# A change to a kernel

A Trainium2 kernel in raw Bass. Each change is traced through the code before it is run; then its result is given, and at the end why.

## The inputs

From the reference program:

~~~python
D_MODEL = 1024
BATCH = 1
SEQ = 256
DEPTH = 2
GRID_W = 64
CTX_LEN = 256
HEAD_DIM = 64
A_HEADS = 8
A_KV_HEADS = 2
A_WINDOW = 128
A_BLOCK = 128
B_HEADS = 8
NA_ROWS = 8
NA_COLS = 16
QA_W = A_HEADS * HEAD_DIM
KVA_W = A_KV_HEADS * HEAD_DIM
QKVB_W = B_HEADS * HEAD_DIM
EVEN_SPLITS = (QA_W, QA_W + KVA_W, QA_W + 2 * KVA_W, QA_W + 2 * KVA_W + QKVB_W, QA_W + 2 * KVA_W + 2 * QKVB_W)
EVEN_IN = QA_W + 2 * KVA_W + 3 * QKVB_W
EVEN_OUT = (A_HEADS + B_HEADS) * HEAD_DIM
C_HEADS = 16
C_Q_RANK = 384
C_KV_RANK = 256
C_NOPE = 64
C_ROPE = 32
C_V = 64
C_IN = C_Q_RANK + C_KV_RANK + C_ROPE
C_OUT = C_HEADS * C_V
Q_BLOCK = 128
D_FF = 4 * D_MODEL
N_EVEN = (DEPTH + 1) // 2
N_ODD = DEPTH // 2
ROPE_THETA = 10000.0
NORM_EPS = 1e-6
NEG_INF = -1e30
DEPTH_2 = 1
EPS = 1e-6
DN_HEADS = 4
DN_DK = 128
DN_DV = 128
DN_KEY = DN_HEADS * DN_DK
DN_VAL = DN_HEADS * DN_DV
DN_CONV = 3
CHUNK = 64
SC_WIDTH = 512
SC_CONV = 3
FN_GROUPS = 4
FN_GROUP_DIM = 128
N_BRANCH = 3
def setup_inputs(seed=0):
    out = dict(first_inputs(seed))
    for name, value in second_inputs(seed + 1).items():
        if name != "x":
            out[name + "_2"] = value
    return out
def setup_inputs(seed=0):
    import zlib
    import numpy as np
    out = dict(_drawn_inputs(seed))
    spreads = {}
    factors = {'norm_mix': 6.616,
     'a_q_norm': 8.0,
     'a_k_norm': 8.0,
     'a_sink': 8.0,
     'b_q_norm': 8.0,
     'b_k_norm': 8.0,
     'b_rpb': 8.0,
     'o_qa_norm': 8.0,
     'o_kva_norm': 6.375,
     'o_qn_nope': 8.0,
     'o_qn_rope': 8.0,
     'o_kn_nope': 8.0,
     'o_kn_rope': 8.0,
     'ctx_2': 52.552,
     'c_ctx_2': 64.0,
     'b_mod_2': 4.518,
     'norm1_g_2': 8.0,
     'dn_a_log_2': 3.57,
     'dn_dt_bias_2': 2.796,
     'dn_onorm_g_2': 200.0,
     'b_gate_2': 22.071,
     'norm2_g_2': 64.0,
     'final_g_2': 28.005,
     'w_fn_out_2': 5.574}
    for name, (base, spread) in spreads.items():
        noise = np.random.default_rng([zlib.crc32(name.encode()), seed]).standard_normal(out[name].shape)
        drawn = base * np.exp(spread * noise) if base else spread * noise
        out[name] = jnp.asarray(drawn.astype(out[name].dtype))
    for name, factor in factors.items():
        out[name] = (out[name] * factor).astype(out[name].dtype)
    return out
~~~

## The kernel

This version passes the check below. Parts that the changes do not touch are left out, as marked.

~~~python
from contextlib import ExitStack
import numpy as np
import concourse.bass as bass
from concourse import mybir
F32 = mybir.dt.float32
F32R = mybir.dt.float32r
ALU = mybir.AluOpType
ACT = mybir.ActivationFunctionType
AX = mybir.AxisListType
P = 128
D = 1024
DC = D // P
LAT = 256
TOK = 512
# ... lines 15 to 17 left out
GRID = 64
HD = 64
EVEN_HEADS = 16
MLA_HEADS = 16
MLA_QK = 96
# ... lines 23 to 26 left out
SIDES = 2
EPS = 1e-6
MASKED = -1e30
LEVELS = [1, 2, 4, 8, 16, 32, 64]
PART = 8
PARTS = 3
MAIN_BANKS = 5
# ... lines 34 to 39 stand in the diff
        out[name] = slice(at, at + n)
        at += n
    return out, at
PARAMS, N_PARAMS = columns(
    [("cond0", 16), ("cond2", 16), ("ada_b0", 96), ("ada_b1", 96), ("ada_b2", 96),
     ("norms0", 32), ("norms1", 32), ("norms2", 32),
     ("gain_even", 13), ("sink", 8),
     ("gain_cq", 3), ("gain_ckv", 2), ("gain_q96", 1), ("gain_kn", 1), ("gain_kr", 1),
# ... lines 48 to 55 stand in the diff
def rope_tables(dims):
    half = dims // 2
    quarter = half // 2
    inv = 10000.0 ** (-np.arange(quarter, dtype=np.float32) / quarter)
    t = np.arange(LAT)
    cos, sin = np.zeros((dims, LAT)), np.zeros((dims, LAT))
    swap = np.zeros((dims, dims))
    for part, pos in enumerate((t // GRID, t % GRID)):
        ang = pos[None, :].astype(np.float32) * inv[:, None].astype(np.float32)
        for second in range(2):
            rows = part * half + second * quarter + np.arange(quarter)
            cos[rows], sin[rows] = np.cos(ang), np.sin(ang)
        a = part * half + np.arange(quarter)
        swap[a, a + quarter] = -1.0
        swap[a + quarter, a] = 1.0
    return cos, sin, swap
def const_arrays():
    i, j = np.arange(P)[:, None], np.arange(P)[None, :]
    shared = np.zeros((P, N_SHARED), np.float32)
    shared[:, SHARED["ident"]] = i == j
    shared[:, SHARED["ones"]] = 1.0
# ... lines 77 to 83 stand in the diff
    scale = HD ** 0.5
    q, k = np.arange(LAT)[:, None], np.arange(LAT)[None, :]
    window = np.where(np.abs(q - k) <= 128, 0.0, MASKED * scale)
    first = np.clip(q % GRID - 8, 0, GRID - 16)
    near = np.where((k % GRID >= first) & (k % GRID < first + 16), 0.0, MASKED * scale)
# ... lines 89 to 98 stand in the diff
    rot = np.zeros((P, MLA_QK))
    rot[64:96, 64:96] = swap.T
    c1[:, C1["rot96"]] = rot
    c2 = np.zeros((P, N_C2), np.float32)
# ... lines 103 to 127 left out
def build(nc, dram, out):
    with ExitStack() as ctx:
# ... lines 130 to 132 left out
        def sem(name):
            if name not in sems:
                sems[name] = ctx.enter_context(nc.semaphore(name))
            return sems[name]
# ... lines 137 to 149 left out
        root = sb("root", 2, TOK)
# ... lines 151 to 159 left out
        eps = shared[:, SHARED["eps"]]
# ... lines 161 to 163 left out
        def k0(name):
            s = C0[name]
            return consts[:, c0_at + s.start:c0_at + s.stop]
        def k1(name):
            s = C1[name]
            return consts[:, c1_at + s.start:c1_at + s.stop]
# ... lines 170 to 185 left out
        qk = take(13, TOK)
        v0 = take(4, 640)
        near = take(8, 2 * LAT)
        prob = [take(TOK) for _ in range(6)]
# ... lines 190 to 192 left out
        q1 = take(MLA_HEADS, LAT)
# ... lines 194 to 196 left out
        ckv = take(2, TOK)
        krope = take(TOK)
        prob1 = [take(TOK) for _ in range(5)]
        probT1 = [take(TOK) for _ in range(4)]
# ... lines 201 to 220 left out
        for name, chunks, width in (("mlp0", 8, TOK), ("mlp1", 16, LAT), ("ffn", FF2 // P, LAT)):
            first = placed[0] + (0 if name == "ffn" else 3 * TOK)
# ... lines 223 to 272 left out
        def filled(eng, tag):
            b, _, n = groups[tag]
            eng.wait_ge(psum_filled[b], n + 1)
        def drained(eng, tag):
            b, n, _ = groups[tag]
            eng.wait_ge(psum_drained[b], n + 1)
        def bank(tag):
            return banks[groups[tag][0]]
        def free(tag):
            return psum_drained[groups[tag][0]]
        def columns512(a):
            return a.rearrange("p a b -> p (a b)").rearrange("p (k c) -> p k c", c=512)
        def even_units():
            units = []
            for c in range(8):
                for t in range(4):
                    for hf in range(2):
# ... lines 290 to 293 left out
                        if t >= 2:
                            bias = None
                        elif a:
                            bias = k0("window")[:, t * LAT:(t + 1) * LAT]
                        else:
                            bias = near[:, 2 * (c - 4) + hf, t * LAT:(t + 1) * LAT]
# ... lines 300 to 317 left out
        ATT = {
            "even": dict(units=even_units(), scale=HD ** -0.5, prob=prob, probT=probT, width=TOK, lag=4),
            "odd": dict(units=odd_units(), scale=MLA_QK ** -0.5, prob=prob1, probT=probT1, width=LAT, lag=4),
        }
        ADA_BATCHES = [(0, 0, 4), (0, 4, 12), (1, 0, 12), (2, 0, 5), (2, 5, 12)]
        ADA_ORDER = [(batch, n, blk) for batch, (n, lo, hi) in enumerate(ADA_BATCHES) for blk in range(lo, hi)]
        ADA_ENDS = [sum(hi - lo for _, lo, hi in ADA_BATCHES[:batch + 1]) for batch in range(len(ADA_BATCHES))]
        ADA_START, ADA_ATT = 4, 25
# ... lines 326 to 344 stand in the diff
                     [("even", c) for c in (0, 1, 2, 3, 12)]),
            "uq": ([q1[0:MLA_QK, i, :] for i in range(MLA_HEADS)], slice(0, MLA_QK), k1("rot96")[0:MLA_QK, :],
                   k1("cos96"), k1("sin96"), rtmp1, [("uq", i) for i in range(MLA_HEADS)]),
            "kr": ([krope[64:96, 0:LAT]], slice(64, 96), k1("rot96")[64:96, 64:96],
                   k1("cos96"), k1("sin96"), rtmp1, [("kr", 0)]),
# ... lines 350 to 355 left out
        def _(pe):
            mm = nc.tensor.matmul
            def open_group(tag, which=None):
                if which is None:
                    g = opened[0]
                    opened[0] += 1
                    b, n = g % MAIN_BANKS, g // MAIN_BANKS
                else:
                    b = SIDE_BANKS + which % 2
                    n = sum(1 for t in groups.values() if t[0] == b)
                groups[tag] = (b, n, n)
                if which is not None:
                    groups[tag] = (b, n, closed[which % 2])
                if n:
                    pe.wait_ge(psum_drained[b], n)
                return banks[b]
            def close(ins, tag):
                if groups[tag][0] >= SIDE_BANKS:
                    closed[groups[tag][0] - SIDE_BANKS] += 1
                ins.then_inc(psum_filled[groups[tag][0]], 1)
# ... lines 376 to 402 left out
            def split_linear(name, blocks, hi, lo, width, tag, before=None, lead=False):
# ... lines 404 to 413 left out
                for blk in blocks:
                    stream.append([name, blk, None])
                    first = m
# ... lines 417 to 452 left out
            def ada_block():
# ... lines 454 to 461 left out
                window = slice(ADA_WIDE - SIDES - row, 2 * ADA_WIDE - SIDES - row)
                for k in range(DC):
                    strip = slice(k % 4 * ADA_WIDE, (k % 4 + 1) * ADA_WIDE)
# ... lines 465 to 476 left out
            def norm(name, width, fill=True):
# ... lines 478 to 480 left out
                mm(b[:, 0:width], ones, sq_sum[:, 0:width], start=True, stop=False)
                if fill:
                    ada_block()
                pe.wait_ge(sem(f"{name}_sq"), DC)
                close(mm(b[:, 0:width], ones, sq[:, (DC - 1) % 2, 0:width], start=False, stop=True), t)
            def mean_of(name, i):
                it = ITEMS[name][i]
                pe.wait_ge(sem(f"{name}_sq"), i + 1)
                t = (name, "mean", i)
# ... lines 490 to 495 stand in the diff
                t = (name, "rot", i)
                b = open_group(t)
                close(mm(b[rows, 0:LAT], swap, acts[i], start=True, stop=True), t)
            def attention(name):
# ... lines 500 to 502 left out
                nprob, nprobT = len(a["prob"]), len(a["probT"])
                for p in range(n + lag + 1):
                    if p < n:
                        pair = [units[2 * p], units[2 * p + 1]]
# ... lines 507 to 570 left out
            items = ITEMS["even"]
            for blk in range(3):
                w = take_block("even_in", blk)
                for mi in range(4):
                    i = blk * 4 + mi
                    product(("even", i), DC, lambda k: w[:, k, mi * P:(mi + 1) * P], lambda k: h[:, k, :],
# ... lines 577 to 595 stand in the diff
            pe.wait_ge(sem("even_roped"), 5)
            pe.wait_ge(sem("near_ready"), 1)
            for t in range(4):
                drained(pe, ("va", t))
                drained(pe, ("vb", t))
            attention("even")
            linear("even_out", lambda k: h[:, k, :], TOK,
                   lambda k: drained(pe, ("even", "o", k)))
# ... lines 604 to 615 left out
            for name, n, width in (("cq", 3, LAT), ("ckv", 2, TOK)):
                t = (name, "ss")
                b = open_group(t, which=n)
                for i in range(n):
                    pe.wait_ge(sem(f"{name}_sq"), i + 1)
# ... lines 621 to 624 left out
            product(("kr", 0), DC, lambda k: w[:, k, P:P + 32], lambda k: h[:, k, :], rows=slice(64, 96))
            release_block(("kr", 0))
            mean_of("kr", 0)
            pe.wait_ge(sem("cq_scaled"), 3)
            for blk in range(2):
                w = take_block("uq", blk)
                for hi in range(8):
                    i = blk * 8 + hi
                    product(("uq", i), 3, lambda k: w[:, k, hi * MLA_QK:(hi + 1) * MLA_QK], lambda k: cq[:, k, :],
# ... lines 634 to 660 stand in the diff
            pe.wait_ge(sem("kr_copied"), MLA_HEADS)
            for i in range(8):
                drained(pe, ("uv", i))
            attention("odd")
# ... lines 665 to 736 left out
            for n in range(8):
# ... lines 738 to 741 left out
                if d == 0:
                    heads(("kk", t), lambda hd: kT[:, hd, t * P:(t + 1) * P], lambda hd: kT[:, hd, t * P:(t + 1) * P],
                          which=0)
# ... lines 745 to 837 left out
        def _(sp):
            def load(dst, src, s):
                sp.dma_start(dst, src).then_inc(sem(s), 16)
# ... lines 841 to 854 left out
        def _(act):
            A = nc.scalar.activation
            def load(dst, src, s):
                act.dma_start(dst, src).then_inc(sem(s), 16)
# ... lines 859 to 865 left out
            def norm(name, width, chunk_ready, shift, presplit=0):
                A(warm[:, :], eps, ACT.Sqrt)
                for c in range(DC):
# ... lines 869 to 873 left out
                    dst = sq[:, c % 2, 0:width] if c else sq_sum[:, 0:width]
                    A(dst, x[:, c, 0:width], ACT.Square).then_inc(sem(f"{name}_sq"), 1)
                t = (name, "ss")
                filled(act, t)
                A(root[:, 0, 0:width], bank(t)[:, 0:width], ACT.Sqrt, bias=eps, scale=1.0 / D).then_inc(free(t), 1)
                if shift is not None:
                    norm_shift(name, width, *shift)
            def norm_shift(name, width, n, at):
                for c in range(DC):
                    for s in range(width // LAT):
                        act.wait_ge(sem(f"{name}_m"), c * (width // LAT) + s + 1)
                        cols = slice(s * LAT, (s + 1) * LAT)
                        ins = A(h[:, c, cols], h[:, c, cols], ACT.Identity, bias=mod[n][:, at + c, s:s + 1])
                    ins.then_inc(sem(f"{name}_h"), 1)
            def ada_copy(batch):
                act.wait_ge(sem("ada_used"), ADA_ENDS[batch])
# ... lines 890 to 895 stand in the diff
                if i >= 2:
                    filled(act, (name, "mean", i - 2))
                A(sq[it["rows"], i % 2, 0:it["w"]], bank(it["tag"])[it["rows"], 0:it["w"]], ACT.Square)\
                    .then_inc(sem(f"{name}_sq"), 1)
            def item_root(name, i):
                it = ITEMS[name][i]
                t = (name, "mean", i)
                filled(act, t)
                if i >= 2:
                    drained(act, ITEMS[name][i - 2]["tag"])
                A(root[it["rows"], i % 2, 0:it["w"]], bank(t)[it["rows"], 0:it["w"]], ACT.Sqrt,
                  bias=eps[it["rows"], :]).then_inc(free(t), 1)
            def copy_out(tag, dst, width=TOK):
                filled(act, tag)
                A(dst, bank(tag)[:, 0:width], ACT.Copy).then_inc(free(tag), 1)
            split = [0]
            def split_until(end):
                while split[0] < end:
# ... lines 914 to 918 left out
                    A(split_part(w_hi, q), raw_part(q), ACT.Copy).then_inc(sem("w_hi_ready"), 1)
# ... lines 920 to 926 left out
            def mlp(name, width, func, end):
# ... lines 928 to 930 left out
                def high(f):
# ... lines 932 to 934 left out
                    A(HID[name][0][:, f % keep, :], relu[name][:, f % 3, 0:width], ACT.Copy).then_inc(sem(f"{name}_hidhi"), 1)
                for step, i in mlp_groups(name):
# ... lines 937 to 944 left out
                    ins.then_inc(free(tag) if name == "ffn" else sem(f"{name}_relu"), 1)
# ... lines 946 to 952 left out
            def attention(name):
# ... lines 954 to 957 left out
                for i in range(n + lag + 1):
                    if name == "even" and i % 2 == 0 and i // 2 - 1 in ada_ended:
                        ada_copy(ada_ended[i // 2 - 1])
                    if i < n:
# ... lines 962 to 966 left out
                        A(a["prob"][i % nprob][:, 0:u["n"]], bank(t)[:, 0:u["n"]], ACT.Exp, bias=stat[:, 1, i:i + 1],
                          scale=a["scale"], accum_out=stat[:, 2, i:i + 1]).then_inc(free(t), 1)
                        if u["sink"] is not None:
                            A(stat[:, 3, i:i + 1], par("sink")[:, u["sink"]:u["sink"] + 1], ACT.Exp,
                              bias=stat[:, 1, i:i + 1]).then_inc(sem("sink_exp"), 1)
                    if lag <= i < n + lag:
# ... lines 973 to 978 left out
                        A(a["probT"][j % nprobT][:, 0:w], bank(t)[:, 0:w], ACT.Copy).then_inc(free(t), 1)
            norm("mix0", TOK, lambda e, c: e.wait_ge(sem("x_in"), 16), None)
            ada_copy(0)
            load(consts[:, 0:N_C0], dram["c0"], "c0_in")
            norm_shift("mix0", TOK, 0, 0)
            for i in range(13):
                if i == 3:
# ... lines 986 to 998 stand in the diff
            norm("mlp0", TOK, lambda e, c: drained(e, ("even_out", c)), None, PARTS)
            split_norm("mlp0", TOK, 0, 24)
            mlp("mlp0", TOK, ACT.Relu, parts_before("mlp_down0"))
# ... lines 1002 to 1004 left out
            for name, n, width, rank in (("cq", 3, LAT, Q_RANK), ("ckv", 2, TOK, KV_RANK)):
                for i in range(n):
# ... lines 1007 to 1009 left out
                    if name == "ckv":
                        filled(act, ("cq", "ss"))
                    A(sq[:, i % 2, 0:width], bank((name, i))[:, 0:width], ACT.Square).then_inc(sem(f"{name}_sq"), 1)
            for at, (name, width, rank) in enumerate((("cq", LAT, Q_RANK), ("ckv", TOK, KV_RANK))):
                t = (name, "ss")
                filled(act, t)
                A(root[:, at, 0:width], bank(t)[:, 0:width], ACT.Sqrt, bias=eps, scale=1.0 / rank).then_inc(free(t), 1)
            item_square("kr", 0)
# ... lines 1018 to 1041 stand in the diff
            norm("mlp1", LAT, lambda e, c: drained(e, ("odd_out", c)), None, PARTS)
            split_norm("mlp1", LAT, 1, 24)
            mlp("mlp1", LAT, ACT.Relu, parts_before("mlp_down1"))
            def mix2_ready(e, c):
# ... lines 1046 to 1049 left out
            A(beta, gsum[:, :, 0:8], ACT.Sigmoid).then_inc(sem("gate_parts"), 1)
            A(dtmp[:, 1], dtmp[:, 1], ACT.Exp, scale=-1.0).then_inc(sem("act_chain"), 1)
            A(decay[:, 0:8], par("a_log"), ACT.Exp).then_inc(sem("gate_parts"), 1)
            act.wait_ge(sem("act_chain"), 1)
            A(dtmp[:, 2], dtmp[:, 1], ACT.Ln, bias=1.0).then_inc(sem("gate_parts"), 1)
            for i in range(12):
                name, dst, width = (("k", kT, TOK), ("v", vT, TOK), ("q", qT, LAT))[i // 4]
                act.wait_ge(sem("conv"), i + 1)
                A(dst[:, i % 4, 0:width], conv[:, i % 3, 0:width], ACT.Silu).then_inc(sem(f"{name}_silu"), 1)
            for i in range(4):
                filled(act, ("z", i))
                A(zs[:, i, :], bank(("z", i))[:, 0:LAT], ACT.Silu).then_inc(free(("z", i)), 1)
            for t in range(4):
                filled(act, ("vt", t))
                A(vtok[t], bank(("vt", t))[:, :].rearrange("p (a b) -> p a b", b=LAT), ACT.Copy).then_inc(free(("vt", t)), 1)
            for i in range(9):
                if i < 8:
# ... lines 1067 to 1071 left out
                    A(sq[:, i % 2, 0:width], src, ACT.Square).then_inc(sem("l2_sq"), 1)
                if i:
# ... lines 1074 to 1078 left out
                    A(root[:, j % 2, 0:width], bank(("l2", j))[:, 0:width], ACT.Sqrt, bias=eps)\
                        .then_inc(free(("l2", j)), 1)
# ... lines 1081 to 1085 left out
            A(eG, G, ACT.Exp).then_inc(sem("G_exp"), 1)
            A(eGL, tG, ACT.Exp).then_inc(sem("G_exp"), 1)
            A(eKD, dtmp[:, 0], ACT.Exp).then_inc(sem("G_exp"), 1)
# ... lines 1089 to 1095 left out
            for t in range(4):
                for d in range(2):
                    n = 2 * t + d
                    act.wait_ge(sem("zA"), n + 1)
                    for hd in range(DN_HEADS):
                        ins = A(zA[:, d, hd * P:(hd + 1) * P], zA[:, d, hd * P:(hd + 1) * P], ACT.Exp,
                                bias=G[:, t, 4 * d + hd:4 * d + hd + 1], scale=-1.0)
                    ins.then_inc(sem("decayA"), 1)
                    if t < 2:
                        act.wait_ge(sem("zB"), n + 1)
                        for hd in range(DN_HEADS):
                            ins = A(zB[:, d, hd * P:(hd + 1) * P], zB[:, d, hd * P:(hd + 1) * P], ACT.Exp,
                                    bias=nG[:, t, 4 * d + hd:4 * d + hd + 1])
# ... lines 1109 to 1129 left out
            for c in range(DC):
                A(gate_hi[:, c, :], h[:, c, 0:LAT], ACT.Copy).then_inc(sem("gate_in_hi"), 1)
            for i in range(24):
                split_until(min(parts_before("gate"), PART_END[("gate", i)] + PARTS))
                filled(act, ("gate", i))
                A(gates[:, i, :], bank(("gate", i))[:, 0:LAT], ACT.Sigmoid, bias=par("b_gate")[:, i:i + 1])\
                    .then_inc(free(("gate", i)), 1)
            for i in range(5):
                if i < 4:
# ... lines 1139 to 1141 left out
                    A(sq[:, i % 2, 0:LAT], onT[:, i, :], ACT.Square).then_inc(sem("on_sq"), 1)
                if i:
# ... lines 1144 to 1146 left out
                    A(root[:, (i - 1) % 2, 0:LAT], bank(("on", i - 1))[:, 0:LAT], ACT.Sqrt, bias=eps, scale=1.0 / P)\
                        .then_inc(free(("on", i - 1)), 1)
# ... lines 1149 to 1157 left out
        def _(dve):
            V = nc.vector
            count = [0]
            def link(ins):
                count[0] += 1
                ins.then_inc(sem("vector_chain"), 1)
                dve.wait_ge(sem("vector_chain"), count[0])
            def ada_bias(batch):
# ... lines 1166 to 1170 left out
                V.tensor_tensor(mod[n][:, at, :].rearrange("p (b m) s -> p b m s", m=4), got,
                                par(f"ada_b{n}").rearrange("p (b m s) -> p b m s", m=4, s=SIDES)[:, lo:hi, :, :], ALU.add)\
                    .then_inc(free(t), 1)
# ... lines 1174 to 1189 left out
            def residual(name, n, at, width, presplit=0):
                for c in range(DC):
# ... lines 1192 to 1194 left out
                    filled(dve, t)
                    for s in range(width // LAT):
                        cols = slice(s * LAT, (s + 1) * LAT)
                        ins = V.scalar_tensor_tensor(out=x[:, c, cols], in0=bank(t)[:, cols],
# ... lines 1199 to 1204 stand in the diff
                r = root[it["rows"], i % 2, 0:it["w"]]
                link(V.reciprocal(r, r))
                for n, (rows, gain, dst) in enumerate(it["outs"]):
                    ins = V.scalar_tensor_tensor(out=dst, in0=bank(it["tag"])[rows, 0:it["w"]], scalar=gain,
                                                 in1=root[rows, i % 2, 0:it["w"]], op0=ALU.mult, op1=ALU.mult)
                    ins.then_inc(sem(f"{name}_part"), 1)
                dve.wait_ge(sem(f"{name}_part"), (i + 1) * len(it["outs"]))
                V.engine_nop().then_inc(sem(f"{name}_scaled"), 1)
                V.engine_nop().then_inc(free(it["tag"]), 1)
            def rope(name, i):
                acts, rows, _, cos, sin, tmp, src = ROPE[name]
                t = (name, "rot", i)
                filled(dve, t)
                if i >= 2:
                    dve.wait_ge(sem(f"{name}_roped"), i - 1)
                V.tensor_tensor(tmp[rows, i % 2, :], bank(t)[rows, 0:LAT], sin[rows, :], ALU.mult)\
                    .then_inc(free(t), 1)
            def attention(name):
# ... lines 1223 to 1226 left out
                for i in range(n + lag + 2):
# ... lines 1228 to 1235 left out
                            ins = V.tensor_scalar(stat[:, 1, i:i + 1], stat[:, 0, i:i + 1], -a["scale"], None, ALU.mult)
                        else:
                            ins = V.tensor_scalar(stat[:, 1, i:i + 1], stat[:, 0, i:i + 1], -a["scale"],
                                                  nsink[:, u["sink"]:u["sink"] + 1], ALU.mult, ALU.min)
# ... lines 1240 to 1251 left out
                    if i >= lag + 2 and units[i - lag - 2]["last"]:
                        c = units[i - lag - 2]["c"]
                        dve.wait_ge(sem(f"{name}_pv"), i - lag - 1)
                        V.tensor_copy(h[:, c, 0:a["width"]], bank((name, "o", c))[:, 0:a["width"]])\
                            .then_inc(free((name, "o", c)), 1)
# ... lines 1257 to 1289 left out
            def mlp(name, width, end, n):
# ... lines 1291 to 1297 left out
                for step, i in mlp_groups(name):
                    if step == "up":
# ... lines 1300 to 1306 left out
                        V.tensor_tensor(relu[name][:, i % 3, 0:width], bank(tb)[:, 0:width], relu[name][:, i % 3, 0:width],
                                        ALU.mult).then_inc(free(tb), 1)
                        drained(dve, tb)
                        V.engine_nop().then_inc(sem(f"{name}_full"), 1)
# ... lines 1311 to 1314 left out
                    else:
# ... lines 1316 to 1323 left out
                        ins.then_inc(free(t), 1)
            nsink = stat[:, 3, 56:64]
            V.memset(cond[:, :, :, :], 0.0).then_inc(sem("cond_zero"), 1)
            dve.wait_ge(sem("consts_in"), 32)
            dve.wait_ge(sem("x_in"), 16)
            norm_root("mix0", TOK)
            ada_bias(0)
# ... lines 1331 to 1339 stand in the diff
                        ins = V.scalar_tensor_tensor(out=near[:, hd, :], in0=near[:, hd, :], scalar=HD ** 0.5,
                                                     in1=k0("near"), op0=ALU.mult, op1=ALU.add)
                    link(ins)
                    V.engine_nop().then_inc(sem("near_ready"), 1)
            for i in range(5):
                rope("even", i)
            attention("even")
# ... lines 1347 to 1354 left out
            for at, (name, n, width, dst) in enumerate((("cq", 3, LAT, cq), ("ckv", 2, TOK, ckv))):
                drained(dve, (name, "ss"))
                link(V.reciprocal(root[:, at, 0:width], root[:, at, 0:width]))
                for i in range(n):
                    t = (name, i)
                    link(V.scalar_tensor_tensor(out=dst[:, i, :], in0=bank(t)[:, 0:width],
                                                scalar=par(f"gain_{name}")[:, i:i + 1], in1=root[:, at, 0:width],
                                                op0=ALU.mult, op1=ALU.mult))
# ... lines 1363 to 1380 stand in the diff
            split_norm("mlp1", LAT, 1, 24)
            mlp("mlp1", LAT, parts_before("mlp_down1"), 1)
            ada_gains(2, 0)
# ... lines 1384 to 1387 left out
            for t in range(4):
                filled(dve, ("ba", t))
                V.tensor_copy(gsum[:, t, :], bank(("ba", t))[:, 0:16]).then_inc(free(("ba", t)), 1)
# ... lines 1391 to 1401 left out
            V.engine_nop().then_inc(sem("g_ready"), 1)
# ... lines 1403 to 1419 left out
            for i in range(12):
# ... lines 1421 to 1427 left out
                V.engine_nop().then_inc(sem("conv"), 1)
                V.engine_nop().then_inc(free(t), 1)
            sc_taps = par("conv_sc").rearrange("p (c t) -> p c t", t=3)
            def short_conv(i):
                filled(dve, ("sx", i))
                drained(dve, ("scc", i))
                V.tensor_tensor(sc_tmp[:, 0, :], bank(("sx", i))[:, 0:LAT], scx[:, i, :], ALU.mult)\
                    .then_inc(free(("sx", i)), 1)
# ... lines 1436 to 1438 left out
            def short_gate(i):
                drained(dve, ("sb", i))
                link(V.tensor_tensor(scx[:, i, :], scx[:, i, :], scb[:, i, :], ALU.mult))
                V.engine_nop().then_inc(sem("sc_ready"), 1)
# ... lines 1443 to 1450 left out
            for t in range(4):
                filled(dve, ("G", t))
                V.tensor_copy(gsum[:, t, :], bank(("G", t))[:, 0:16]).then_inc(free(("G", t)), 1)
# ... lines 1454 to 1458 left out
            V.engine_nop().then_inc(sem("G_parts"), 1)
# ... lines 1460 to 1467 left out
            def spread(m):
                return m.unsqueeze(1).to_broadcast([P, DN_HEADS, P])
            def masked_sums(n):
# ... lines 1471 to 1474 left out
                V.engine_nop().then_inc(sem("zA"), 1)
                if t < 2:
                    link(V.tensor_tensor(by_head(zB[:, d, :]), by_head(bank(tg)[:, :]), spread(k2(f"offT{d}")),
                                         ALU.subtract))
                    V.engine_nop().then_inc(sem("zB"), 1)
                V.engine_nop().then_inc(free(tg), 1)
            def decayed(n):
# ... lines 1482 to 1485 left out
                dst = Amat[:, t, :] if d == 0 else zC
# ... lines 1487 to 1491 left out
                if d:
                    V.engine_nop().then_inc(free(tk), 1)
                    V.tensor_tensor(Amat[:, t, :], Amat[:, t, :], zC, ALU.add).then_inc(sem("A_ready"), 1)
                    dve.wait_ge(sem("A_ready"), t + 1)
                if t < 2:
# ... lines 1497 to 1499 left out
                    if d:
                        V.engine_nop().then_inc(free(tq), 1)
# ... lines 1502 to 1508 left out
            def take_off(n):
                li, t = divmod(n, 4)
                filled(dve, ("tt", li, t))
                V.tensor_tensor(Y[:, t, :], Y[:, t, :], bank(("tt", li, t))[:, :], ALU.subtract)\
                    .then_inc(free(("tt", li, t)), 1)
# ... lines 1514 to 1538 left out
            for s in range(4):
                for d in range(2):
# ... lines 1541 to 1548 left out
                    dst = Xb[d] if s == 0 else BV[d]
# ... lines 1550 to 1553 left out
                    if s == 0:
                        V.engine_nop().then_inc(sem("X_ready"), 1)
                    if s < 3:
# ... lines 1557 to 1559 left out
                        V.engine_nop().then_inc(sem("KD_ready"), 1)
                if s:
                    for d in range(2):
# ... lines 1563 to 1569 left out
                        V.engine_nop().then_inc(free(("ks", d, s)), 1)
                        V.engine_nop().then_inc(sem("X_ready"), 1)
                for d in range(2):
                    t = SCAN[d][s]
                    if t < 2:
# ... lines 1575 to 1580 left out
                        V.engine_nop().then_inc(free(("o1", d, s)), 1)
                for d in range(2):
                    t = SCAN[d][s]
                    if s < 3:
# ... lines 1585 to 1593 left out
                        V.engine_nop().then_inc(free(("S", d, s)), 1)
                    if t < 2:
                        filled(dve, ("o2", d, s))
                        link(V.tensor_tensor(otok[:, t, :], otok[:, t, :], bank(("o2", d, s))[:, :], ALU.add))
                        V.engine_nop().then_inc(free(("o2", d, s)), 1)
            V.engine_nop().then_inc(sem("o_ready"), 1)
            V.engine_nop().then_inc(sem("o_ready"), 1)
            ada_bias(4)
            for t in range(2):
                filled(dve, ("oT", t))
                V.tensor_copy(onT[:, :, t * P:(t + 1) * P], by_head(bank(("oT", t))[:, :])).then_inc(free(("oT", t)), 1)
# ... lines 1605 to 1616 left out
            for at, name in ((8, "sc_out"), (16, "fn_out"), (0, "dn_out")):
                for c in range(DC):
# ... lines 1619 to 1621 left out
                    V.tensor_tensor(gates[:, at + c, :], gates[:, at + c, :], bank(t)[:, 0:LAT], ALU.mult)\
                        .then_inc(free(t), 1)
# ... lines 1624 to 1636 left out
            for c in range(DC):
                V.scalar_tensor_tensor(out=h[:, c, 0:LAT], in0=x[:, c, 0:LAT], scalar=par("final_g")[:, c:c + 1],
                                       in1=root[:, 0, 0:LAT], op0=ALU.mult, op1=ALU.mult).then_inc(sem("result"), 1)
        @block.gpsimd
        def _(pool):
            def rope(name, i):
                acts, rows, _, cos, _, tmp, src = ROPE[name]
                t = (name, "rot", i)
                filled(pool, t)
                pool.wait_ge(sem(f"{name}_scaled"), src[i][1] + 1)
                nc.gpsimd.tensor_tensor(acts[i], acts[i], cos[rows, :], ALU.mult).then_inc(sem(f"{name}_cos"), 1)
                pool.wait_ge(sem(f"{name}_cos"), i + 1)
                drained(pool, t)
                nc.gpsimd.tensor_tensor(acts[i], acts[i], tmp[rows, i % 2, :], ALU.add)\
                    .then_inc(sem(f"{name}_roped"), 1)
                pool.wait_ge(sem(f"{name}_roped"), i + 1)
            def add_squares(name, width):
                for c in range(1, DC - 1):
                    pool.wait_ge(sem(f"{name}_sq"), c + 1)
                    if c > 1:
                        pool.wait_ge(sem(f"{name}_added"), c - 1)
                    nc.gpsimd.tensor_tensor(sq_sum[:, 0:width], sq_sum[:, 0:width], sq[:, c % 2, 0:width], ALU.add)\
                        .then_inc(sem(f"{name}_added"), 1)
            add_squares("mix0", TOK)
            for i in range(5):
# ... lines 1662 to 1671 stand in the diff
                nc.gpsimd.tensor_copy(k1h[64:96, hd, :], krope[64:96, :]).then_inc(sem("kr_copied"), 1)
            add_squares("mlp1", LAT)
            add_squares("mix2", TOK)
            drained(pool, ("vt", 3))
# ... lines 1676 to 1683 left out
            def spread(name, li):
# ... lines 1685 to 1715 left out
def kernel(**inputs):
# ... lines 1717 to 1726 left out
        return np.repeat(column(v), 2, axis=1)
# ... lines 1728 to 1734 left out
        return np.stack([column(u), column(v)], axis=2).reshape(P, -1)
# ... lines 1736 to 1783 left out
    near = a["b_rpb"][0][:, dr, dc].reshape(8, 2, P, LAT).transpose(2, 0, 1, 3).reshape(P, 8, 2 * LAT)
# ... lines 1785 to 1796 left out
~~~

## The check

Each version is built for the chip and then run in the instruction-level simulator with its race detector on. The run must end, and the outputs must be finite and agree with the reference within bounds. A version can fail by a data race, a semaphore race, a deadlock, NaN or inf, wrong values, a read of memory that it has not written, or a refusal by the build. The simulator fills memory that was never written with NaN and refuses most reads of bytes that still belong to an earlier tile. The race detector takes semaphore waits and drains, with what follows from them, as order. Queue order serves between TensorE's matmuls and transposes, except in the row-tile case below; on another engine it does not order a compute instruction's write after an earlier compute instruction's read, whatever the distance. It also counts as data races, when nothing orders them, two engines on one PSUM bank and 32-partition quadrant, reads included; two matmuls from different row tiles of one tiling mode into one bank and quadrant; and two Pool instructions in which different Q7 cores both read or both write the same 16 partitions, the cores being counted from each operand's start partition. A wait on an engine's compute instruction covers its earlier compute instructions. Most reads of SBUF or PSUM bytes last written under another tensor's name are refused, padding included.

## Change 1, to the kernel above

~~~diff
--- before.py
+++ after.py
@@ -34,6 +34,7 @@
 ADA_BANK = 5
 SIDE_BANKS = 6
 ADA_WIDE = 32
+STRIP = 32
 def columns(sizes):
     at, out = 0, {}
     for name, n in sizes:
@@ -48,8 +49,8 @@
      ("conv_qkv", 36), ("conv_sc", 12), ("a_log", 8), ("dt_bias", 8), ("onorm", 1),
      ("b_gate", 24), ("final_g", 8)])
 SHARED, N_SHARED = columns([("ident", P), ("ones", P), ("eps", 1), ("fold", ADA_WIDE)])
-C0, N_C0 = columns([("pair", P), ("rot", P), ("cos", LAT), ("sin", LAT), ("window", 2 * LAT), ("near", 2 * LAT)])
-C1, N_C1 = columns([("pair", P), ("mean96", MLA_QK), ("rot96", MLA_QK), ("cos96", LAT), ("sin96", LAT)])
+C0, N_C0 = columns([("avg", STRIP), ("spread", P), ("rot", P), ("cos", LAT), ("sin", LAT), ("window", 2 * LAT), ("near", 2 * LAT)])
+C1, N_C1 = columns([("avg", STRIP), ("spread", P), ("avg96", STRIP), ("spread96", MLA_QK), ("mean_kr", STRIP), ("rot96", MLA_QK), ("cos96", LAT), ("sin96", LAT)])
 C2, N_C2 = columns([("until0", P), ("until1", P), ("off0", P), ("off1", P), ("offT0", P), ("offT1", P),
                     ("between", P * len(LEVELS)), ("within", P * len(LEVELS)),
                     ("dft_tok", 4 * LAT), ("dft_cos", P), ("dft_nsin", P)])
@@ -77,7 +78,8 @@
     shared[:, SHARED["eps"]] = EPS
     shared[:, SHARED["fold"]] = np.tile(np.eye(ADA_WIDE), (P // ADA_WIDE, 1))
     c0 = np.zeros((P, N_C0), np.float32)
-    c0[:, C0["pair"]] = (i // HD == j // HD) / HD
+    strip, spread = np.arange(STRIP)[None, :], (i % STRIP == j // HD).astype(np.float32)
+    c0[:, C0["avg"]], c0[:, C0["spread"]] = (i // HD == strip) / HD, spread
     cos, sin, swap = rope_tables(HD)
     c0[:, C0["cos"]], c0[:, C0["sin"]] = np.tile(cos, (2, 1)), np.tile(sin, (2, 1))
     c0[:, C0["rot"]] = np.kron(np.eye(2), swap).T
@@ -89,10 +91,11 @@
     for name, m in (("window", window), ("near", near)):
         c0[:, C0[name]] = m.reshape(2, P, LAT).transpose(1, 0, 2).reshape(P, 2 * LAT)
     c1 = np.zeros((P, N_C1), np.float32)
-    c1[:, C1["pair"]] = (i // HD == j // HD) / HD
-    mean = np.zeros((P, MLA_QK))
-    mean[:64, :64], mean[64:96, 64:96] = 1 / 64, 1 / 32
-    c1[:, C1["mean96"]] = mean
+    c1[:, C1["avg"]], c1[:, C1["spread"]] = (i // HD == strip) / HD, spread
+    mean = np.zeros((P, STRIP))
+    mean[:64, 0], mean[64:96, 1] = 1 / 64, 1 / 32
+    c1[:, C1["avg96"]], c1[:, C1["spread96"]] = mean, spread[:, :MLA_QK]
+    c1[:, C1["mean_kr"]] = 1 / 32
     cos, sin, swap = rope_tables(32)
     c1[:64, C1["cos96"]] = 1.0
     c1[64:96, C1["cos96"]], c1[64:96, C1["sin96"]] = cos, sin
@@ -326,19 +329,24 @@
         ada_steps = [5 * j // 4 for j in range(ADA_ATT)]
         ada_ended = {ada_steps[ADA_ENDS[batch] - ADA_START - 1]: batch for batch in (1, 2, 3)}
         def even_items():
-            return [dict(tag=("even", i), rows=slice(0, P), w=TOK, mat=k0("pair"), scale=1.0,
+            return [dict(tag=("even", i), rows=slice(0, P), w=TOK, avg=k0("avg"), spread=k0("spread"),
+                         squares=prob, raw=qk[:, i, :],
                          outs=[(slice(0, P), par("gain_even")[:, i:i + 1], qk[:, i, :])]) for i in range(13)]
         def q_items():
-            return [dict(tag=("uq", i), rows=slice(0, MLA_QK), w=LAT, mat=k1("mean96")[0:MLA_QK, :], scale=1.0,
+            return [dict(tag=("uq", i), rows=slice(0, MLA_QK), w=LAT, avg=k1("avg96")[0:MLA_QK, :], spread=k1("spread96"),
+                         squares=prob1, raw=q1[0:MLA_QK, i, :],
                          outs=[(slice(0, MLA_QK), par("gain_q96")[0:MLA_QK, :], q1[0:MLA_QK, i, :])])
                     for i in range(MLA_HEADS)]
         def k_items():
-            return [dict(tag=("uk", i), rows=slice(0, P), w=TOK, mat=k1("pair"), scale=1.0,
+            raws = probT1 + prob1[4:]
+            return [dict(tag=("uk", i), rows=slice(0, P), w=TOK, avg=k1("avg"), spread=k1("spread"),
+                         squares=prob1, raw=raws[i % RAWS],
                          outs=[(slice(hf * HD, hf * HD + HD), par("gain_kn")[hf * HD:hf * HD + HD, :],
                                 k1h[0:HD, 2 * i + hf, :]) for hf in range(2)]) for i in range(8)]
         def kr_items():
-            return [dict(tag=("kr", 0), rows=slice(64, 96), w=TOK, mat=k1("mean96")[64:96, 64:96], scale=1.0,
+            return [dict(tag=("kr", 0), rows=slice(64, 96), w=TOK, mat=k1("mean_kr")[64:96, :],
                          outs=[(slice(64, 96), par("gain_kr")[64:96, :], krope[64:96, :])])]
+        RAWS = 5
         ITEMS = {"even": even_items(), "uq": q_items(), "uk": k_items(), "kr": kr_items()}
         ROPE = {
             "even": ([qk[:, c, 0:LAT] for c in (0, 1, 2, 3, 12)], slice(0, P), k0("rot"), k0("cos"), k0("sin"), rtmp,
@@ -490,6 +498,23 @@
                 b = open_group(t, which=i)
                 close(mm(b[it["rows"], 0:it["w"]], it["mat"], sq[it["rows"], i % 2, 0:it["w"]],
                          start=True, stop=True), t)
+            def means_of(name, g):
+                items = ITEMS[name][4 * g:4 * g + 4]
+                t = (name, "mean", g)
+                b = open_group(t, which=g)
+                for j, it in enumerate(items):
+                    pe.wait_ge(sem(f"{name}_sq"), 4 * g + j + 1)
+                    ins = mm(b[j * STRIP:(j + 1) * STRIP, 0:it["w"]], it["avg"], it["squares"][j][it["rows"], 0:it["w"]],
+                             start=True, stop=True)
+                close(ins, t)
+            def spread_of(name, g, first=0, count=4):
+                pe.wait_ge(sem(f"{name}_inverse"), g + 1)
+                for i in range(4 * g + first, min(4 * g + first + count, len(ITEMS[name]))):
+                    it, strip = ITEMS[name][i], slice(i % 4 * STRIP, (i % 4 + 1) * STRIP)
+                    t = (name, "spread", i)
+                    b = open_group(t)
+                    close(mm(b[it["rows"], 0:it["w"]], it["spread"][strip, :], root[strip, g % 2, 0:it["w"]],
+                             start=True, stop=True), t)
             def rope(name, i):
                 acts, rows, swap, _, _, _, src = ROPE[name]
                 pe.wait_ge(sem(f"{name}_scaled"), src[i][1] + 1)
@@ -577,19 +602,25 @@
                             before=h_ready("mix0") if i == 0 else None)
                     if mi == 3:
                         release_block(("even", i))
-                    if i:
-                        mean_of("even", i - 1)
+                    if i and i % 4 == 0:
+                        means_of("even", i // 4 - 1)
+                    if i % 4 == 1 and i > 4:
+                        spread_of("even", i // 4 - 1)
             w = take_block("even_in_a", 0)
             product(("even", 12), DC, lambda k: w[:, k, 0:P], lambda k: h[:, k, :])
-            mean_of("even", 11)
+            means_of("even", 2)
             for t in range(4):
                 product(("va", t), DC, lambda k: h[:, k, t * P:(t + 1) * P], lambda k: w[:, k, P:2 * P], width=P)
                 if t == 1:
-                    mean_of("even", 12)
+                    means_of("even", 3)
+                if t == 3:
+                    spread_of("even", 2)
             release_block(("va", 3))
             w = take_block("even_in", 3)
             for t in range(4):
                 product(("vb", t), DC, lambda k: h[:, k, t * P:(t + 1) * P], lambda k: w[:, k, :])
+                if t == 0:
+                    spread_of("even", 3)
                 rope("even", t)
             release_block(("vb", 3))
             rope("even", 4)
@@ -634,27 +665,41 @@
                             rows=slice(0, MLA_QK), width=LAT)
                     if hi == 7:
                         release_block(("uq", i))
-                    if i:
-                        mean_of("uq", i - 1)
-                    if i >= 3:
-                        rope("uq", i - 3)
-            mean_of("uq", 15)
+                    if i and i % 4 == 0:
+                        means_of("uq", i // 4 - 1)
+                    if i >= 7 and i % 4 == 3:
+                        spread_of("uq", i // 4 - 1, 0, 2)
+                    if i >= 8 and i % 4 == 0:
+                        spread_of("uq", i // 4 - 2, 2, 2)
+                    if i >= 9:
+                        rope("uq", i - 9)
             rope("kr", 0)
             w = take_block("ukv", 0)
             pe.wait_ge(sem("ckv_scaled"), 2)
             for i in range(8):
                 product(("uk", i), 2, lambda k: w[:, k, i * P:(i + 1) * P], lambda k: ckv[:, k, :])
-                if i < 3:
-                    rope("uq", 13 + i)
-                if i:
-                    mean_of("uk", i - 1)
+                if i == 0:
+                    means_of("uq", 3)
+                if i == 0:
+                    spread_of("uq", 2, 2, 2)
+                if i in (2, 3):
+                    spread_of("uq", 3, 2 * (i - 2), 2)
+                if i == 4:
+                    means_of("uk", 0)
+                if i >= 6:
+                    spread_of("uk", 0, 2 * (i - 6), 2)
+                rope("uq", 7 + i)
+            rope("uq", 15)
             release_block(("uk", 7))
-            mean_of("uk", 7)
             w = take_block("ukv", 1)
             for t in range(4):
                 for half in range(2):
                     product(("uv", 2 * t + half), 2, lambda k: ckv[:, k, t * P:(t + 1) * P],
                             lambda k: w[:, k, half * 512:(half + 1) * 512])
+                if t == 0:
+                    means_of("uk", 1)
+                if t >= 2:
+                    spread_of("uk", 1, 2 * (t - 2), 2)
             release_block(("uv", 7))
             pe.wait_ge(sem("uq_roped"), MLA_HEADS)
             pe.wait_ge(sem("uk_scaled"), 8)
@@ -890,6 +935,24 @@
                 if batch:
                     filled(act, ("adaT", batch - 1))
                 A(ada_row, banks[ADA_BANK][:, :], ACT.Copy).then_inc(sem("ada_copied"), 1)
+            def group_root(name, g):
+                t = (name, "mean", g)
+                items = ITEMS[name][4 * g:4 * g + 4]
+                rows, w = slice(0, len(items) * STRIP), items[0]["w"]
+                filled(act, t)
+                if g >= 2:
+                    filled(act, (name, "spread", 4 * g - 5))
+                A(root[rows, g % 2, 0:w], bank(t)[rows, 0:w], ACT.Sqrt, bias=eps[rows, :]).then_inc(free(t), 1)
+            def item_raw(name, i):
+                it = ITEMS[name][i]
+                if i % 4 == 0 and i:
+                    group_root(name, i // 4 - 1)
+                filled(act, it["tag"])
+                A(it["squares"][i % 4][it["rows"], 0:it["w"]], bank(it["tag"])[it["rows"], 0:it["w"]], ACT.Square)\
+                    .then_inc(sem(f"{name}_sq"), 1)
+                if name == "uk" and i >= RAWS:
+                    act.wait_ge(sem("uk_scaled"), i - RAWS + 1)
+                A(it["raw"], bank(it["tag"])[it["rows"], 0:it["w"]], ACT.Copy).then_inc(free(it["tag"]), 1)
             def item_square(name, i):
                 it = ITEMS[name][i]
                 filled(act, it["tag"])
@@ -986,13 +1049,11 @@
                     load(near[:, :, :], dram["near"], "near_in")
                 if i == 6:
                     load(consts[:, N_C0:N_C0 + N_C1], dram["c1"], "c1_in")
-                item_square("even", i)
-                if i:
-                    item_root("even", i - 1)
+                item_raw("even", i)
             for t in range(4):
                 copy_out(("va", t), v0[:, t, 512:640], P)
                 if t == 1:
-                    item_root("even", 12)
+                    group_root("even", 3)
             for t in range(4):
                 copy_out(("vb", t), v0[:, t, 0:512])
             attention("even")
@@ -1018,24 +1079,20 @@
             drained(act, ("cq", 2))
             item_root("kr", 0)
             filled(act, ("kr", "mean", 0))
+            drained(act, ("kr", 0))
+            drained(act, ("ckv", 1))
             for i in range(16):
-                item_square("uq", i)
-                if i == 1:
-                    drained(act, ("kr", 0))
-                    drained(act, ("ckv", 1))
-                if i:
-                    item_root("uq", i - 1)
-            item_root("uq", 15)
+                item_raw("uq", i)
             for i in range(8):
                 if i == 0:
-                    filled(act, ("uq", "mean", 15))
-                item_square("uk", i)
-                if i == 1:
-                    drained(act, ("uq", 15))
-                if i:
-                    item_root("uk", i - 1)
-            item_root("uk", 7)
+                    group_root("uq", 3)
+                    filled(act, ("uq", "spread", 11))
+                if i == 4:
+                    filled(act, ("uq", "spread", 15))
+                item_raw("uk", i)
             for i in range(8):
+                if i == 2:
+                    group_root("uk", 1)
                 copy_out(("uv", i), v1[:, i // 2, (i % 2) * 512:(i % 2 + 1) * 512])
             attention("odd")
             act.dma_start(consts[:, 0:N_C2], dram["c2"]).then_inc(sem("c2_in"), 16)
@@ -1199,6 +1256,25 @@
                                                      scalar=mod[n][:, at + c, s:s + 1], in1=x[:, c, cols],
                                                      op0=ALU.mult, op1=ALU.add)
                     ins.then_inc(free(t), 1)
+            def group_inverse(name, g):
+                items = ITEMS[name][4 * g:4 * g + 4]
+                rows = slice(0, len(items) * STRIP)
+                drained(dve, (name, "mean", g))
+                V.reciprocal(root[rows, g % 2, 0:items[0]["w"]], root[rows, g % 2, 0:items[0]["w"]])\
+                    .then_inc(sem(f"{name}_inverse"), 1)
+            def group_scale(name, g, first=0, count=4):
+                for i in range(4 * g + first, min(4 * g + first + count, len(ITEMS[name]))):
+                    it = ITEMS[name][i]
+                    t = (name, "spread", i)
+                    filled(dve, t)
+                    drained(dve, it["tag"])
+                    for rows, gain, dst in it["outs"]:
+                        V.scalar_tensor_tensor(out=dst, in0=it["raw"][rows, :], scalar=gain,
+                                               in1=bank(t)[rows, 0:it["w"]], op0=ALU.mult, op1=ALU.mult)\
+                            .then_inc(sem(f"{name}_part"), 1)
+                    dve.wait_ge(sem(f"{name}_part"), (i + 1) * len(it["outs"]))
+                    V.engine_nop().then_inc(sem(f"{name}_scaled"), 1)
+                    V.engine_nop().then_inc(free(t), 1)
             def item_scale(name, i):
                 it = ITEMS[name][i]
                 drained(dve, (name, "mean", i))
@@ -1331,9 +1407,10 @@
             ada_gains(0, 0)
             norm_scale("mix0", TOK, 0, 0)
             link(V.tensor_scalar(nsink, par("sink"), -1.0, None, ALU.mult))
-            for i in range(13):
-                item_scale("even", i)
-                if i == 9:
+            for g in range(4):
+                group_inverse("even", g)
+                group_scale("even", g)
+                if g == 1:
                     dve.wait_ge(sem("c0_in"), 16)
                     dve.wait_ge(sem("near_in"), 16)
                     for hd in range(8):
@@ -1363,18 +1440,22 @@
                     V.engine_nop().then_inc(free(t), 1)
                     V.engine_nop().then_inc(sem(f"{name}_scaled"), 1)
             item_scale("kr", 0)
-            for i in range(16):
-                item_scale("uq", i)
-                if i >= 3:
-                    rope("uq", i - 3)
-            dve.wait_ge(sem("uq_roped"), 13)
-            rope("kr", 0)
-            for i in range(8):
-                if i == 1:
-                    dve.wait_ge(sem("kr_roped"), 1)
-                if i < 3:
-                    rope("uq", 13 + i)
-                item_scale("uk", i)
+            group_inverse("uq", 0)
+            for g in range(4):
+                group_scale("uq", g)
+                if g < 3:
+                    group_inverse("uq", g + 1)
+                if g == 2:
+                    rope("kr", 0)
+                if g < 3:
+                    for i in range(4 * g, 4 * g + 4):
+                        rope("uq", i)
+            for g in range(2):
+                group_inverse("uk", g)
+                if g == 0:
+                    for i in range(12, 16):
+                        rope("uq", i)
+                group_scale("uk", g)
             attention("odd")
             residual("odd_out", 1, 16, LAT, PARTS)
             ada_gains(1, 1)
@@ -1662,10 +1743,10 @@
                 rope("even", i)
             add_squares("mlp0", TOK)
             add_squares("mix1", TOK)
-            for i in range(13):
+            for i in range(8):
                 rope("uq", i)
             rope("kr", 0)
-            for i in range(13, 16):
+            for i in range(8, 16):
                 rope("uq", i)
             pool.wait_ge(sem("kr_roped"), 1)
             for hd in range(MLA_HEADS):
~~~

### Trace

1. The diff, hunk by hunk.
- STRIP = 32. The "pair" and "mean96" matrices become averaging matrices (32 columns) and spreading matrices. N_C0 and N_C1 change.
- const_arrays fills avg, spread, avg96, spread96 and mean_kr.
- Items gain `squares` (prob or prob1) and `raw` (qk, q1, or probT1 plus prob1[4]). kr keeps `mat`.
- PE gets means_of (one side bank, four 32-partition strips) and spread_of (a main bank per item, rhs is root).
- The PE order in the even, uq, uk and uv parts is regrouped.
- ACT gets group_root and item_raw. The PSUM item is freed by ACT's Copy.
- DVE gets group_inverse and group_scale, and its order of scales and ropes changes.
- Pool moves rope kr from after uq 12 to after uq 7.

2. Are the matrices right? For even, avg column 0 averages rows 0-63 and column 1 rows 64-127; columns 2-31 are zero. Root there is sqrt(1e-6), its reciprocal about 1000, and spread multiplies those rows by 0, so they stay finite. Spread row 32s+0 feeds outputs 0-63 and row 32s+1 feeds 64-127. For uq, spread96 has 96 columns: 0-63 take row 0 and 64-95 take row 1, matching avg96. mean_kr[64:96] is [32, 32] of 1/32, which replaces the old block. The values agree.

3. Are the matmul forms legal? means_of writes b[0:32], b[32:64], b[64:96] and b[96:128], each M=32 with the same rows, so these are column tiles of one row tile in different quadrants. Each start=True clears only its own quadrant, by the Trainium skill's PSUM page. spread_of uses K=32 at partition 0, 32, 64 or 96, and each item has its own main bank, reopened only after a drain. Row tiles do not meet in a bank. The dtype of root, a matmul operand in spread_of, is set in left-out lines.

4. group_scale reads in0 from SBUF raw and in1 from PSUM, so only one tensor input comes from PSUM. For uk, half 1 has raw and gain both starting at partition 64. Legal.

5. Are squares and root reused safely in the even part? item_raw(4) calls group_root(0), whose `filled(act, t)` on mean 0 comes before prob[0] is overwritten. group_root(2) overwrites root[:, 0] after `filled(act, (name, "spread", 4 * g - 5))`, spread 3, the last reader of group 0. group_root(3) waits for spread 7. Both orders close.

6. Can the even main banks lock? Number main groups from even 0 = 0, taking one per product: even 0-5 are 0-5, spreads 0-3 are 6-9, even 6-8 are 10-12, even 9 is 13, spreads 4-7 are 14-17, even 10-12 are 18-20, va 0-3 are 21-24, spreads 8-11 are 25-28, vb0 is 29, spread 12 is 30 and rope 0 is 31. With MAIN_BANKS = 5, group g waits for the drain of g-5.
- Spread 3 (9) waits for even 4, freed by ACT after group_root(0); mean 0 is already closed.
- Even 7 (11) waits for spread 0, freed by DVE group_scale(0), which needs nothing later.
- Spread 7 (17) waits for even 8; ACT needs mean 1, issued after product 8. Fine.
- Spread 11 (28) waits for va2 (23); ACT copies va2 after group_root(3), and mean 3 is issued after va1. Fine.
- Vb3 (36) waits for rope 0 (31). DVE reaches it after group_scale(3), whose spread 12 is group 30. Fine.
The even part does not lock.

7. Now uq, numbered from uq 0 = 0. PE order:
- i=0..6: uq 0-6 are 0-6, with mean 0 in a side bank at i=4.
- i=7: uq 7 is 7; `spread_of("uq", i // 4 - 1, 0, 2)` gives spread 0 = 8 and spread 1 = 9.
- i=8: uq 8 is 10, mean 1 in a side bank, spreads 2 and 3 are 11 and 12.
- i=9: uq 9 is 13, rope 0 is 14.
- i=10: uq 10 is 15, rope 1 is 16.
- i=11: uq 11 is 17, spread 4 is 18, spread 5 is 19, rope 2 is 20.
- i=12: uq 12 is 21, mean 2 in a side bank, spread 6 is 22, spread 7 is 23, then rope 3 is 24.

8. The first waits: group 9 waits for uq 4, freed by ACT after group_root(0), whose mean closed at i=4. Group 13 waits for spread 0, freed by group_scale(0). Group 19 waits for rope 0 (14): DVE runs group_scale(0), group_inverse(1), then rope 0, and mean 1 is closed and rooted by item_raw(8). All are met.

9. Is group 23 met? `pe.wait_ge(psum_drained[b], n)` for spread 7 needs group 18, spread 4, drained. Only `V.engine_nop().then_inc(free(t), 1)` in group_scale("uq", 1) frees spread 4. DVE's order is

`group_scale("uq", g)` / `group_inverse("uq", g + 1)` / `for i in range(4 * g, 4 * g + 4): rope("uq", i)`.

So with g=0 it runs ropes 0, 1, 2 and 3 before group_scale(1). DVE's rope 3 begins with `filled(dve, t)` on ("uq", "rot", 3). PE closes that group only in `rope("uq", i - 9)` at i=12, written after `spread_of("uq", i // 4 - 2, 2, 2)`.

10. The cycle is: PE at spread 7 waits for spread 4's drain; DVE, which would drain it, waits in rope 3; rope 3's matmul stands behind spread 7 on PE. Could a side bank or another engine break it? spread_of and rope both call open_group(t) with no `which`, so both take main banks. ACT frees only items and means. Pool's rope 3 itself waits for rot 3. Does the count depend on the starting bank? No: 18 and 23 differ by five whatever the offset. Between them stand spread 5, rope 2, uq 12 and spread 6. The body of product is left out, but ACT waits for and frees one group under the tag ("uq", 12), so it opens one; more would not free spread 4 either.

11. The remaining places, briefly. The uk raws cycle over five tiles with `act.wait_ge(sem("uk_scaled"), i - RAWS + 1)` before reuse, which orders DVE's read before the Copy. Pool's earlier rope kr agrees with DVE's position after group_scale("uq", 2), since Pool ropes 0-7 precede it on both sides. None of this is reached.

12. Weighing: no race or bad operand appears before the uq part in the printed lines. The circular wait at i=12 follows from fixed queue orders and a bank count, so it holds on every schedule. The forecast is that PE, DVE and then ACT and Pool stop in the uq projection, a deadlock. The remaining doubt lies in left-out lines such as root's dtype and the product body.

Verdict before the run: it deadlocks (chance of passing: 4 in 100).

### Result

The version deadlocked.

~~~text
DeadlockException: Deadlock detected!
simulate(): machine quiescent with 15 timeline(s) still parked — deadlock:
  Core 0: PE waits for ACT, ACT waits for PE.
  Core 0: PE is stuck at I-3453 (Matmult, kernel.py:516): psum_drained0 (Sem108) is 54 and must be >= 55. ACT I-11227 (Activation, kernel.py:955) would add 1, but comes 12 instructions after I-11210, where ACT is stuck; 97 more instructions would add to it.
  Core 0: ACT is stuck at I-11210 (Activation, kernel.py:951): psum_filled2 (Sem102) is 55 and must be >= 56. PE I-3460 (Matmult, kernel.py:398) would add 1, but comes 5 instructions after I-3453, where PE is stuck; 96 more instructions would add to 
~~~

## Trying a fix

Steps 9 and 10 found it: PE's I-3453 is spread 7, whose missing drain (`psum_drained0` 54 of 55) is spread 4's. ACT's I-11210 awaits uq 13 (`psum_filled2`); I-11227 only increments the same bank later. DVE repeats the slip before uq groups 2, 3 and uk group 0.

~~~diff
--- before.py
+++ after.py
@@ -1442,19 +1442,20 @@
             item_scale("kr", 0)
             group_inverse("uq", 0)
-            for g in range(4):
+            for g, turns in enumerate(((0, 1), (2, 3, 4, 5), (6, 7, 8), (9, 10, 11, 12))):
                 group_scale("uq", g)
                 if g < 3:
                     group_inverse("uq", g + 1)
-                if g == 2:
-                    rope("kr", 0)
-                if g < 3:
-                    for i in range(4 * g, 4 * g + 4):
-                        rope("uq", i)
+                for i in turns:
+                    if i == 8:
+                        dve.wait_ge(sem("uq_roped"), 7)
+                        rope("kr", 0)
+                        dve.wait_ge(sem("kr_roped"), 1)
+                    rope("uq", i)
             for g in range(2):
                 group_inverse("uk", g)
+                group_scale("uk", g)
                 if g == 0:
-                    for i in range(12, 16):
+                    for i in range(13, 16):
                         rope("uq", i)
-                group_scale("uk", g)
             attention("odd")
             residual("odd_out", 1, 16, LAT, PARTS)
~~~

DVE now scales each group before any rope that PE issues behind its last spread, so every bank wait in step 7's numbering, carried through uk and uv, closes. The two added waits order the kr rope's use of `rtmp1` slot 0 after Pool's rope 6 and before rope 8, a race the deadlock could hide. Left-out buffer placement and later attention code remain the main risk; passing is likely. Chance of passing: 77 in 100.

The patched version passed the check.

The pass bears out the order: with DVE's calls rearranged, the uq and uk parts run to the end (the patched version was not run on a chip). It cures the fault, keeping the strips and grouped roots. It also adds order that change 1 did not have: DVE waits for Pool's rope 6 before rope kr, and for Pool's rope kr before rope 8. No run tested those two waits alone, so their need rests on the code.

## Why change 1 failed

The deciding rule, in-order queues over a ring of five banks, comes from the code: a group's drain may not stand, on the draining engine, behind a wait for a group that PE issues at or after the one that reuses its bank. Before the change DVE called `item_scale("uq", i)` and then `rope("uq", i - 3)`, item by item as PE issued them.

A chip would hang too: the Trainium skill's page on debugging hangs names an unsatisfiable set of semaphore waits as a cause.

The trace in hindsight. The verdict was right, and steps 7 to 10 decided it; they hold. Step 11, however, passes over further cycles, which the failing run never reached. DVE's rope 7 (group 37) stands before `group_scale("uq", 2)`, yet PE's spread 10 (group 35), issued before rope 7, needs spread 8 (group 30) drained by that call. The patched version runs that call before rope 6.

Step 11 also checks only the order of rope kr and misses its scratch. kr and uq share `rtmp1`, and the change deleted DVE's waits for `uq_roped` 13 and `kr_roped` 1. DVE's kr rope then writes slot 0 on rows 64 to 95 with only `uq_roped` 6 awaited, so Pool's uq rope 6 may still be reading it, and rope 8 rewrites slot 0 without awaiting `kr_roped`. The patched version adds `dve.wait_ge(sem("uq_roped"), 7)` and `dve.wait_ge(sem("kr_roped"), 1)` around rope kr.

Step 10 rested partly on the unprinted body of product; the bank numbers in the message support one group per product. The printed part of the message names only PE and ACT; that DVE stands in rope 3 follows from the code. The doubt about the dtype of root is not what stopped this version.

To carry over. When PSUM groups share a ring of banks and a consumer's work is regrouped, number the groups in PE order. Check that each group's drain comes, on the draining engine, before any wait that needs, directly or through another engine, a group issued at or after the one that reuses its bank.
